# Pooling mixer layer and gated state-space layer over prompt and sample tokens

A Trainium2 kernel in Tile, and a series of changes to it. Each change is traced through the code, then its result is given.

The kernel handles two passes `h`, each of 512 prompt tokens and four samples of eight tokens, laid out in tiles of 128 channels by 544 columns. `layer0` projects, forms windowed means, mixes and gates them, and adds the result to `X`; `layer1` runs a short convolution, a chunked state-space scan and a gated, normalised output projection. `product` takes each fp32 operand as a float32r high and low part and accumulates three matmuls per step in a PSUM tile of the two-slot tag `big`, which an `evac` closure then reads. Halos, scan states and row statistics pass between chunks and passes through SBUF tiles and small DRAM tiles. Tile orders all accesses by their data dependences and by the slots of each tag, and later passes are interleaved with the `finish` closures of earlier ones.

## The inputs

The reference program's inputs, by name, type and shape:

~~~text
x_prompt: float32 [1, 1024, 1024]
x_sample: float32 [8, 8, 1024]
state_pool: float32 [1, 8, 15, 2048]
state_conv: float32 [1, 8, 3, 3072]
state_ssm: float32 [1, 8, 32, 64, 128]
norm_w: float32 [2, 1024]
pool_in_w: float32 [1, 1024, 4096]
pool_mix_w: float32 [1, 4, 512, 512]
pool_scale: float32 [1, 2048]
pool_out_w: float32 [1, 2048, 1024]
ssd_in_w: float32 [1, 1024, 5152]
ssd_conv_w: float32 [1, 4, 3072]
ssd_conv_b: float32 [1, 3072]
ssd_dt_bias: float32 [1, 32]
ssd_A_log: float32 [1, 32]
ssd_D: float32 [1, 32]
ssd_norm_w: float32 [1, 2048]
ssd_out_w: float32 [1, 2048, 1024]
final_norm_w: float32 [1024]
~~~

## The kernel

This version passes the check below.

~~~python
from contextlib import ExitStack
import numpy as np
import concourse.bass as bass
import concourse.tile as tile
from concourse import mybir
from concourse._compat import with_exitstack
F32 = mybir.dt.float32
F32R = mybir.dt.float32r
AF = mybir.ActivationFunctionType
ALU = mybir.AluOpType
PSUM = bass.MemoryType.PSUM
DRAM = bass.MemoryType.DRAM
P = 128
D = 1024
DI = 2048
KT = D // P
NG = 4
NH = 32
HD = 64
NS = 128
LP = 512
NB = 4
LS = 8
SM = NB * LS
T = LP + SM
NC2 = T // 2
TQ = T // 4
HALO = 15
US = HALO + LS
UW = HALO + LP + NB * US
CH = 3
CS = CH + LS
CW = CH + LP + NB * CS
Q = 128
NCH = LP // Q
EPS = 1e-6
WINDOWS = (2, 4, 8, 16)
C_ID = 0
C_ONE = C_ID + 128
C_SMASK = C_ONE + 128
C_FOLD = C_SMASK + SM
C_ROW = C_FOLD + SM
C_COL = C_ROW + NB
C_INV = C_COL + NB * SM
C_END = C_INV + 16
V_NW = 0
V_SC = V_NW + 2 * KT
V_CW = V_SC + 16
V_CB = V_CW + 24 * 4
V_D = V_CB + 24
V_SN = V_D + 16
V_FN = V_SN + 16
V_DB = V_FN + KT
V_AL = V_DB + 1
V_END = V_AL + 1
def constants():
    c = np.zeros((P, C_END), np.float32)
    c[:, C_ID:C_ID + 128] = np.eye(128)
    c[:, C_ONE:C_ONE + 128] = 1.0
    j, i = np.meshgrid(np.arange(SM), np.arange(SM), indexing="ij")
    m = (j <= i) & (j // LS == i // LS)
    for r in range(3):
        c[r * SM:(r + 1) * SM, C_SMASK:C_SMASK + SM] = m
        for b in range(NB):
            c[r * SM + b * LS:r * SM + (b + 1) * LS, C_ROW + b] = 1.0
    for r in range(2):
        c[r * SM:(r + 1) * SM, C_FOLD:C_FOLD + SM] = np.eye(SM)
    for b in range(NB):
        c[:, C_COL + b * SM + b * LS:C_COL + b * SM + (b + 1) * LS] = 1.0
    c[:, C_INV:C_INV + 16] = np.float32(1.0) / np.arange(1, 17, dtype=np.float32)
    return c
@with_exitstack
def pool_ssd_step(ctx, tc, xin, spool, sconv, sssm, w_pin, w_mix, w_pout, w_sin, w_dt, w_sout, params, consts,
                  y_out, pool_p, pool_s, conv_p, conv_s, ssm_p, ssm_s):
    nc = tc.nc
    V, S, G, PE = nc.vector, nc.scalar, nc.gpsimd, nc.tensor
    cp = ctx.enter_context(tc.tile_pool(name="cp", bufs=1))
    wp = ctx.enter_context(tc.tile_pool(name="wp", bufs=2))
    hp = ctx.enter_context(tc.tile_pool(name="hp", bufs=1))
    sp = ctx.enter_context(tc.tile_pool(name="sp", bufs=1))
    big = ctx.enter_context(tc.tile_pool(name="big", bufs=2, space=PSUM))
    sps = ctx.enter_context(tc.tile_pool(name="sps", bufs=1, space=PSUM))
    dp = ctx.enter_context(tc.tile_pool(name="dp", bufs=1, space=DRAM))
    cst = cp.tile([P, C_END], F32, name="cst")
    par = cp.tile([P, V_END], F32, name="par")
    nc.sync.dma_start(out=par, in_=params)
    ident = cst[:, C_ID:C_ID + 128]
    ones = cst[:, C_ONE:C_ONE + 128]
    idr = cp.tile([P, P], F32R, name="idr")
    acol = cp.tile([P, 1], F32, name="acol")
    uc = cp.tile([P, 16, HALO], F32, name="uc")
    cc = cp.tile([P, 24, CH], F32, name="cc")
    x2d = [dp.tile([KT, P, T], F32, name=f"x2d{h}") for h in range(2)]
    rstd = [None, None]
    lowv = [2, 0]
    def pcol(i):
        return par[:, i:i + 1]
    def unit(src, cols=1024):
        raw = wp.tile([P, 1024], F32, name="raw")
        nc.sync.dma_start(out=raw[:, :cols], in_=src)
        hi = wp.tile([P, 1024], F32R, name="whi")
        lo = wp.tile([P, 1024], F32R, name="wlo")
        S.copy(hi[:, :cols], raw[:, :cols])
        eng = V if lowv[0] and lowv[1] % lowv[0] == 0 else G
        lowv[1] += 1
        eng.tensor_tensor(out=lo[:, :cols], in0=raw[:, :cols], in1=hi[:, :cols], op=ALU.subtract)
        return hi, lo
    def product(m, hi, lo, act, kts, width, off, evac):
        for n in range(2):
            cols = slice(n * NC2, (n + 1) * NC2)
            ps = big.tile([P, 512], F32, name="big")[:m, :NC2]
            first = True
            for kt in range(kts):
                wsl = slice(kt * width + off, kt * width + off + m)
                ah, al = act[kt]
                for a, (w, x) in enumerate(((hi, ah), (hi, al), (lo, ah))):
                    PE.matmul(ps, w[:, wsl], x[:, cols], start=first, stop=kt == kts - 1 and a == 2)
                    first = False
            evac(n, ps)
    def half(ap, n):
        return ap[:, n * NC2:(n + 1) * NC2]
    def to_stream(dst, halo, step, r=None):
        def put(out, ps, r):
            if r is None:
                S.copy(out, ps)
            else:
                V.tensor_tensor(out=out, in0=ps, in1=r, op=ALU.mult)
        def seq(x):
            return x.rearrange("p (b l) -> p b l", b=NB)
        def evac(n, ps):
            if n == 0:
                put(dst[:, halo:halo + NC2], ps, None if r is None else r[:, :NC2])
            else:
                k = LP - NC2
                put(dst[:, halo + NC2:halo + LP], ps[:, :k], None if r is None else r[:, NC2:LP])
                v = seq(dst[:, halo + LP:halo + LP + NB * step])
                put(v[:, :, halo:], seq(ps[:, k:]), None if r is None else seq(r[:, LP:]))
        return evac
    def add_total(ps, x, first, last):
        for r in range(4):
            PE.matmul(ps[r * 32:(r + 1) * 32], ones[:, :32], x[:, r * TQ:(r + 1) * TQ], start=first, stop=last)
    def rsqrt(ps, count):
        dts = sp.tile([P, 5, TQ], F32, name="dts")
        v, r, t = (dts[:, k] for k in range(3))
        V.tensor_scalar(out=v, in0=ps, scalar1=1.0 / count, scalar2=EPS, op0=ALU.mult, op1=ALU.add)
        S.activation(out=r, in_=v, func=AF.Sqrt)
        V.reciprocal(out=r, in_=r)
        V.tensor_tensor(out=t, in0=r, in1=r, op=ALU.mult)
        V.tensor_tensor(out=t, in0=t, in1=v, op=ALU.mult)
        V.tensor_scalar(out=t, in0=t, scalar1=-0.5, scalar2=1.5, op0=ALU.mult, op1=ALU.add)
        V.tensor_tensor(out=r, in0=r, in1=t, op=ALU.mult)
        out = hp.tile([P, T], F32, name="rr")
        for n in range(2):
            pr = sps.tile([P, 512], F32, name="tr", bufs=2)[:, :NC2]
            for k in range(2):
                q = n * 2 + k
                PE.matmul(pr[:, k * TQ:(k + 1) * TQ], ident[:, q * 32:q * 32 + 1].broadcast_to([P, P]), r, start=True,
                          stop=True)
            V.tensor_copy(out=half(out, n), in_=pr)
        return out
    def rsqrt_of(acc, count):
        ps = sps.tile([P, 512], F32, name="tr", bufs=2)[:, :TQ]
        add_total(ps, acc, True, True)
        return rsqrt(ps, count)
    def squares(tiles):
        acc = hp.tile([P, T], F32, name="ssq")
        for i, x in enumerate(tiles):
            if i == 0:
                S.activation(out=acc, in_=x, func=AF.Square)
            else:
                sq = sp.tile([P, T], F32, name="sq", bufs=3)
                S.activation(out=sq, in_=x, func=AF.Square)
                G.tensor_tensor(out=acc, in0=acc, in1=sq, op=ALU.add)
        return acc
    def staged(src, d):
        st = sp.tile([P, T], F32, name="sq", bufs=3)
        nc.sync.dma_start(out=st, in_=src[d])
        return st
    def normed(src, r, layer):
        act = []
        for d in range(KT):
            st = staged(src, d)
            V.tensor_tensor(out=st, in0=st, in1=r, op=ALU.mult)
            ah = hp.tile([P, T], F32R, name=f"ah{d}")
            al = hp.tile([P, T], F32R, name=f"al{d}")
            w = pcol(V_NW + layer * KT + d)
            S.activation(out=ah, in_=st, func=AF.Copy, scale=w)
            V.scalar_tensor_tensor(out=al, in0=st, scalar=w, in1=ah, op0=ALU.mult, op1=ALU.subtract)
            act.append((ah, al))
        return act
    def raw_act(X):
        act = []
        for d in range(KT):
            ah = hp.tile([P, T], F32R, name=f"ah{d}")
            al = hp.tile([P, T], F32R, name=f"al{d}")
            w = pcol(V_NW + d)
            S.activation(out=ah, in_=X[d], func=AF.Copy, scale=w)
            V.scalar_tensor_tensor(out=al, in0=X[d], scalar=w, in1=ah, op0=ALU.mult, op1=ALU.subtract)
            act.append((ah, al))
        return act
    def split(x, tag, t, scale=None):
        hl = sp.tile([P, 2, T], F32R, name=f"{tag}{t}")
        h, lo = hl[:, 0], hl[:, 1]
        if scale is None:
            S.copy(h, x)
            G.tensor_tensor(out=lo, in0=x, in1=h, op=ALU.subtract)
        else:
            S.activation(out=h, in_=x, func=AF.Copy, scale=scale)
            V.scalar_tensor_tensor(out=lo, in0=x, scalar=scale, in1=h, op0=ALU.mult, op1=ALU.subtract)
        return h, lo
    def project(src, act, u, evac):
        hi, lo = unit(src[u])
        product(P, hi, lo, act, KT, P, 0, evac)
    def silu_part(src, act, u, t, r=None):
        z = sp.tile([P, T], F32, name=f"z{t}")
        def evac(n, ps):
            if r is not None:
                V.tensor_tensor(out=half(z, n), in0=ps, in1=half(r, n), op=ALU.mult)
                ps = half(z, n)
            S.activation(out=half(z, n), in_=ps, func=AF.Silu)
        project(src, act, u, evac)
        return z
    def out_units(src, g, y, sink):
        for dpair in range(4):
            hi, lo = unit(src[g * 4 + dpair])
            for dd in range(2):
                product(P, hi, lo, y, 4, 256, dd * P, sink(dpair * 2 + dd))
    def layer0(h, act, pending, nxt, X=None, rs=None):
        def get_x():
            for d in range(KT):
                X[d] = hp.tile([P, T], F32, name=f"X{d}")
                nc.sync.dma_start(out=X[d], in_=xin[h, d])
        def u_part(g):
            tiles = []
            for t in range(4):
                m = g * 4 + t
                u = sp.tile([P, UW], F32, name="u", bufs=2)
                if h == 0:
                    G.memset(u[:, :HALO], 0.0)
                else:
                    G.tensor_copy(out=u[:, :HALO], in_=uc[:, m])
                nc.sync.dma_start(out=u[:, HALO + LP:], in_=spool[h, m])
                project(w_pin, act, m, to_stream(u, HALO, US, rs))
                us = u[:, HALO + LP:].rearrange("p (b l) -> p b l", b=NB)
                nc.sync.dma_start(out=pool_s[h, m], in_=u[:, HALO + LP:])
                G.tensor_copy(out=uc[:, m], in_=u[:, LP:LP + HALO])
                w = WINDOWS[g]
                s, k, i = u, 1, 0
                while k < w:
                    lo = HALO if 2 * k == w else 2 * k - 1
                    n = sp.tile([P, UW], F32, name=f"win{i % 2}")
                    V.tensor_tensor(out=n[:, lo:], in0=s[:, lo:], in1=s[:, lo - k:UW - k], op=ALU.add)
                    s, k, i = n, 2 * k, i + 1
                p = sp.tile([P, T], F32, name="sq", bufs=3)
                V.scalar_tensor_tensor(out=p[:, :LP], in0=s[:, HALO:HALO + LP], scalar=1.0 / w,
                                       in1=u[:, HALO:HALO + LP], op0=ALU.mult, op1=ALU.subtract)
                ss = s[:, HALO + LP:].rearrange("p (b l) -> p b l", b=NB)
                V.scalar_tensor_tensor(out=p[:, LP:].rearrange("p (b l) -> p b l", b=NB), in0=ss[:, :, HALO:],
                                       scalar=1.0 / w, in1=us[:, :, HALO:], op0=ALU.mult, op1=ALU.subtract)
                if h == 0:
                    V.tensor_tensor(out=p[:, :w - 1], in0=s[:, HALO:HALO + w - 1],
                                    in1=cst[:, C_INV:C_INV + w - 1], op=ALU.mult)
                    V.tensor_tensor(out=p[:, :w - 1], in0=p[:, :w - 1], in1=u[:, HALO:HALO + w - 1],
                                    op=ALU.subtract)
                tiles.append(split(p, "p", t))
            return tiles
        def z_part(g):
            return [silu_part(w_pin, act, 16 + g * 4 + t, t, rs) for t in range(4)]
        def mix_part(g, p, z):
            tiles = []
            for mp in range(2):
                hi, lo = unit(w_mix[g * 2 + mp])
                for tt in range(2):
                    t = mp * 2 + tt
                    y = z[t]
                    def gate(n, ps):
                        V.scalar_tensor_tensor(out=half(y, n), in0=ps, scalar=pcol(V_SC + g * 4 + t),
                                               in1=half(z[t], n), op0=ALU.mult, op1=ALU.mult)
                    product(P, hi, lo, p, 4, 256, tt * P, gate)
                    tiles.append(split(y, "y", t))
            return tiles
        def sink(d):
            return lambda n, ps: V.tensor_tensor(out=half(X[d], n), in0=half(X[d], n), in1=ps, op=ALU.add)
        p0 = u_part(0)
        if pending:
            pending()
        if X is None:
            X = {}
            get_x()
        z0 = z_part(0)
        p1 = u_part(1)
        y0 = mix_part(0, p0, z0)
        z1 = z_part(1)
        p2 = u_part(2)
        out_units(w_pout, 0, y0, sink)
        y1 = mix_part(1, p1, z1)
        z2 = z_part(2)
        p3 = u_part(3)
        out_units(w_pout, 1, y1, sink)
        y2 = mix_part(2, p2, z2)
        z3 = z_part(3)
        nact = nxt()
        out_units(w_pout, 2, y2, sink)
        y3 = mix_part(3, p3, z3)
        if h == 1:
            nc.sync.dma_start(out=pool_p, in_=uc)
        def finish():
            out_units(w_pout, 3, y3, sink)
            for d in range(KT):
                nc.sync.dma_start(out=x2d[h][d], in_=X[d])
            rstd[h] = rsqrt_of(squares([X[d] for d in range(KT)]), D)
        return finish, nact
    acd = [dp.tile([NCH, NH, Q], F32, name=f"acd{h}") for h in range(2)]
    ecd = [dp.tile([NCH, NH, Q], F32, name=f"ecd{h}") for h in range(2)]
    d1 = [dp.tile([4, P, LS], F32, name=f"d1{h}") for h in range(2)]
    asd = [dp.tile([NH, SM], F32, name=f"asd{h}") for h in range(2)]
    esd = [dp.tile([NH, SM], F32, name=f"esd{h}") for h in range(2)]
    hsd = dp.tile([NG, 2, P, 2 * P], F32, name="hsd")
    hst = {}
    xpair = [None]
    def dt_part(h, act):
        hi, lo = unit(w_dt, KT * NH)
        dts = sp.tile([P, 5, TQ], F32, name="dts")
        v, e, s, q, ac = (dts[:, k] for k in range(5))
        b = par[:NH, V_DB:V_DB + 1]
        def put(c, o, ps):
            n = ps.shape[1]
            V.tensor_scalar(out=v[c * NH:(c + 1) * NH, o:o + n], in0=ps, scalar1=b, scalar2=None, op0=ALU.add)
        def evac(n, ps):
            t0 = n * NC2
            for c in range(NCH):
                lo_, hi_ = max(c * Q, t0), min((c + 1) * Q, t0 + NC2)
                if lo_ < hi_:
                    put(c, lo_ - c * Q, ps[:, lo_ - t0:hi_ - t0])
            if n == 1:
                for c in range(NB):
                    put(c, Q, ps[:, LP - t0 + c * LS:LP - t0 + (c + 1) * LS])
        product(NH, hi, lo, act, KT, NH, 0, evac)
        V.scalar_tensor_tensor(out=e, in0=v, scalar=-1.0, in1=v, op0=ALU.mult, op1=ALU.min)
        S.activation(out=e, in_=e, func=AF.Exp)
        V.tensor_scalar(out=q, in0=e, scalar1=2.0, scalar2=None, op0=ALU.add)
        V.reciprocal(out=q, in_=q)
        V.tensor_tensor(out=s, in0=e, in1=q, op=ALU.mult)
        V.tensor_tensor(out=e, in0=s, in1=s, op=ALU.mult)
        V.tensor_scalar(out=q, in0=e, scalar1=1.0 / 17, scalar2=None, op0=ALU.mult)
        for n in range(7, 0, -1):
            V.scalar_tensor_tensor(out=q, in0=q, scalar=1.0 / (2 * n + 1), in1=e, op0=ALU.add, op1=ALU.mult)
        V.scalar_tensor_tensor(out=q, in0=q, scalar=1.0, in1=s, op0=ALU.add, op1=ALU.mult)
        V.tensor_scalar(out=v, in0=v, scalar1=0.0, scalar2=None, op0=ALU.max)
        dt, a, ea, de = v, e, s, q
        V.scalar_tensor_tensor(out=dt, in0=q, scalar=2.0, in1=v, op0=ALU.mult, op1=ALU.add)
        V.tensor_scalar(out=a, in0=dt, scalar1=acol, scalar2=None, op0=ALU.mult)
        for sl in (slice(0, Q), slice(Q, TQ)):
            V.tensor_tensor_scan(out=ac[:, sl], data0=ones[:, :sl.stop - sl.start], data1=a[:, sl], initial=0.0,
                                 op0=ALU.mult, op1=ALU.add)
            S.activation(out=de[:, sl], in_=ac[:, sl], func=AF.Exp, scale=-1.0, bias=ac[:, sl.stop - 1:sl.stop])
        S.activation(out=ea, in_=ac, func=AF.Exp)
        V.tensor_tensor(out=de, in0=de, in1=dt, op=ALU.mult)
        nc.sync.dma_start(out=acd[h].rearrange("c h i -> (c h) i"), in_=ac[:, :Q])
        nc.sync.dma_start(out=ecd[h].rearrange("c h i -> (c h) i"), in_=ea[:, :Q])
        for k, x in enumerate((ac, dt, de, ea)):
            nc.sync.dma_start(out=d1[h][k], in_=x[:, Q:])
        cd = sp.tile([P, 2, P], F32, name="cd")
        V.tensor_scalar(out=cd[:, 0], in0=ident, scalar1=ea[:, Q - 1:Q], scalar2=None, op0=ALU.mult)
        V.tensor_scalar(out=cd[:, 1], in0=ident, scalar1=ea[:, TQ - 1:TQ], scalar2=None, op0=ALU.mult)
        pc = sps.tile([P, 2 * P], F32, name="tr", bufs=2)
        PE.matmul(pc, ones, cd.rearrange("p a b -> p (a b)"), start=True, stop=True)
        cdb = sp.tile([P, (NCH + NB) * NH], F32, name="cdb")
        S.copy(cdb, pc)
        nat = sp.tile([P, 3, P], F32, name="nat")
        pt = sps.tile([P, 3, P], F32, name="tr", bufs=2)
        for k, x in enumerate((ac, dt, de)):
            PE.transpose(pt[:, k], x[:, :Q], ident)
        S.mul(nat[:, 0], pt[:, 0], -1.0)
        S.copy(nat[:, 1:], pt[:, 1:])
        d2 = sp.tile([NH, 4, NB, LS], F32, name="d2")
        for k in range(4):
            nc.sync.dma_start(out=d2[:, k], in_=d1[h][k].rearrange("(b h) l -> h b l", b=NB))
        nc.sync.dma_start(out=asd[h], in_=d2[:, 0].rearrange("h b l -> h (b l)"))
        nc.sync.dma_start(out=esd[h], in_=d2[:, 3].rearrange("h b l -> h (b l)"))
        d3 = sp.tile([NH, 3, 3, SM], F32, name="cd")
        for k in range(3):
            G.tensor_copy(out=d3[:, k], in_=d2[:, k:k + 1].rearrange("h k b l -> h k (b l)").broadcast_to([NH, 3, SM]))
        sat = sp.tile([3 * SM, 3, NH], F32, name="sat")
        pt = sps.tile([P, 3, NH], F32, name="tr", bufs=2)
        for k in range(3):
            PE.transpose(pt[:3 * SM, k], d3[:, k].rearrange("p r s -> p (r s)"), ident[:NH, :NH])
        S.mul(sat[:, 0], pt[:3 * SM, 0], -1.0)
        S.copy(sat[:, 1:], pt[:3 * SM, 1:])
        return nat, sat, cdb
    def conv_part(h, act, g, j):
        ti = g * 4 + j if j < 4 else 16 + (j - 4) * 4 + g
        x = sp.tile([P, UW], F32, name="u", bufs=2)
        if h == 0:
            G.memset(x[:, :CH], 0.0)
        else:
            G.tensor_copy(out=x[:, :CH], in_=cc[:, ti])
        nc.sync.dma_start(out=x[:, CH + LP:CW], in_=sconv[h, ti])
        project(w_sin, act, 16 + ti, to_stream(x, CH, CS))
        nc.sync.dma_start(out=conv_s[h, ti], in_=x[:, CH + LP:CW])
        G.tensor_copy(out=cc[:, ti], in_=x[:, LP:LP + CH])
        n = CW - CH
        a = sp.tile([P, UW], F32, name=f"win{j % 2}")
        S.activation(out=a[:, :n], in_=x[:, :n], func=AF.Identity, scale=pcol(V_CW + ti * 4), bias=pcol(V_CB + ti))
        for k in range(1, 4):
            V.scalar_tensor_tensor(out=a[:, :n], in0=x[:, k:k + n], scalar=pcol(V_CW + ti * 4 + k),
                                   in1=a[:, :n], op0=ALU.mult, op1=ALU.add)
        if j < 4:
            if j % 2 == 0:
                xpair[0] = sp.tile([P, 2, T], F32, name=f"p{2 + j // 2}")
            o = xpair[0][:, j % 2]
        else:
            o = sp.tile([P, T], F32, name="sq", bufs=3)
        th = sp.tile([P, UW], F32, name="u", bufs=2)
        S.activation(out=th[:, :n], in_=a[:, :n], func=AF.Tanh)
        V.scalar_tensor_tensor(out=o[:, :LP], in0=th[:, :LP], scalar=1.0, in1=a[:, :LP], op0=ALU.add, op1=ALU.mult)
        def seq(v):
            return v[:, CH + LP:CH + LP + NB * CS].rearrange("p (b l) -> p b l", b=NB)[:, :, :LS]
        V.scalar_tensor_tensor(out=o[:, LP:].rearrange("p (b l) -> p b l", b=NB), in0=seq(th), scalar=1.0, in1=seq(a),
                               op0=ALU.add, op1=ALU.mult)
        return xpair[0] if j < 4 else split(o, "pq"[g % 2], j - 4)
    def three(ps, ah, al, bh, bl):
        for a, (w, x) in enumerate(((ah, bh), (ah, bl), (al, bh))):
            PE.matmul(ps, w, x, start=a == 0, stop=a == 2)
    def ssd_common(B, C):
        Bh, Bl = B
        Ch, Cl = C
        out = []
        for c in range(NCH):
            cs = slice(c * Q, (c + 1) * Q)
            pb = sps.tile([P, 2, NS], F32R, name="tr", bufs=2)
            PE.transpose(pb[:, 0], Bh[:, cs], idr)
            PE.transpose(pb[:, 1], Bl[:, cs], idr)
            Bn = sp.tile([P, 2, NS], F32R, name="Bn", bufs=NCH)
            S.copy(Bn, pb)
            pS = sps.tile([P, Q], F32, name="tr", bufs=2)
            three(pS, Bh[:, cs], Bl[:, cs], Ch[:, cs], Cl[:, cs])
            Sm = sp.tile([P, 1, Q], F32, name="Sm", bufs=NCH)
            S.copy(Sm[:, 0], pS)
            out.append((Bn, Sm))
        return out
    def ssd(h, g, q, x, C, com, nat, cdb):
        Ch, Cl = C
        for c in range(NCH):
            cs = slice(c * Q, (c + 1) * Q)
            Bn, Sm = com[c]
            if True:
                h0 = g * 8 + q * 4
                bA = sp.tile([P, 4, Q], F32, name="bA", bufs=2)
                nc.sync.dma_start(out=bA, in_=acd[h][c:c + 1, h0:h0 + 4].broadcast_to([P, 4, Q]))
                G.affine_select(out=bA, in_=bA, pattern=[[0, 4], [1, Q]], compare_op=ALU.is_ge, fill=-1e30, base=0,
                                channel_multiplier=-1)
                L = sp.tile([P, 4, Q], F32, name="L", bufs=2)
                for e in range(4):
                    S.activation(out=L[:, e], in_=bA[:, e], func=AF.Exp, bias=nat[:, 0, c * NH + h0 + e:c * NH + h0 + e + 1])
                V.tensor_tensor(out=L, in0=L, in1=Sm.broadcast_to([P, 4, Q]), op=ALU.mult)
                Wh = sp.tile([P, 4, Q], F32R, name="Wh", bufs=1)
                Wl = sp.tile([P, 4, Q], F32R, name="Wl", bufs=1)
                S.copy(Wh, L)
                V.tensor_tensor(out=Wl, in0=L, in1=Wh, op=ALU.subtract)
                px = sps.tile([P, 2 * P], F32, name="tr", bufs=2)
                for k in range(2):
                    PE.transpose(px[:, k * P:(k + 1) * P], x[:, k, cs], ident)
                xd = sp.tile([P, 2, 2 * P], F32, name="xd")
                for k in range(2):
                    V.tensor_tensor(out=xd[:, k].rearrange("p (e d) -> p e d", e=4),
                                    in0=px.rearrange("p (e d) -> p e d", e=4),
                                    in1=nat[:, 1 + k, c * NH + h0:c * NH + h0 + 4, None].broadcast_to([P, 4, HD]), op=ALU.mult)
                xh = sp.tile([P, 2, 2 * P], F32R, name="xh", bufs=2)
                xl = sp.tile([P, 2, 2 * P], F32R, name="xl", bufs=2)
                S.copy(xh, xd)
                V.tensor_tensor(out=xl, in0=xd, in1=xh, op=ALU.subtract)
                pd = sps.tile([P, 2, 2, Q], F32, name="dg")
                for k in range(2):
                    sl = slice(k * P, (k + 1) * P)
                    three(pd[:, k], xh[:, 0, sl], xl[:, 0, sl], Wh[:, 2 * k:2 * k + 2], Wl[:, 2 * k:2 * k + 2])
                for k in range(2):
                    S.activation(out=x[:, k, cs], in_=x[:, k, cs], func=AF.Copy, scale=pcol(V_D + g * 4 + q * 2 + k))
                for r in range(2):
                    rs = slice(r * 64, (r + 1) * 64)
                    V.tensor_tensor(out=x[rs, :, cs], in0=x[rs, :, cs], in1=pd[rs, :, r], op=ALU.add)
                prev = hst.get((g, q))
                if prev is not None:
                    bE = sp.tile([P, 2, Q], F32, name="bE", bufs=2)
                    ev = ecd[h][c:c + 1, h0:h0 + 4].rearrange("c (k r) i -> c r k i", r=2)
                    for r in range(2):
                        nc.sync.dma_start(out=bE[r * 64:(r + 1) * 64], in_=ev[:, r].broadcast_to([64, 2, Q]))
                    po = sps.tile([P, 2, Q], F32, name="of")
                    hf, hh, hl = prev
                    for k in range(2):
                        sl = slice(k * P, (k + 1) * P)
                        three(po[:, k], hh[:, sl], hl[:, sl], Ch[:, cs], Cl[:, cs])
                    y = sp.tile([P, 2, Q], F32, name="yt", bufs=1)
                    V.tensor_tensor(out=y, in0=po, in1=bE, op=ALU.mult)
                    G.tensor_tensor(out=x[:, :, cs], in0=x[:, :, cs], in1=y, op=ALU.add)
                pst = sps.tile([P, 2 * P], F32, name="stt")
                three(pst, Bn[:, 0], Bn[:, 1], xh[:, 1], xl[:, 1])
                last = h == 1 and c == NCH - 1
                if prev is None:
                    hf = sp.tile([P, 2 * P], F32, name=f"hf{q}")
                    S.copy(hf, pst)
                else:
                    hv = hf.rearrange("p (e d) -> p e d", e=4)
                    G.tensor_tensor(out=hv, in0=hv, in1=cdb[:, c * NH + h0:c * NH + h0 + 4, None].broadcast_to([P, 4, HD]),
                                    op=ALU.mult)
                    V.tensor_tensor(out=hf, in0=hf, in1=pst, op=ALU.add)
                if last:
                    nc.sync.dma_start(out=ssm_p[g, q], in_=hf)
                else:
                    if c < NCH - 1:
                        hh = sp.tile([P, 2 * P], F32R, name=f"hh{q}", bufs=1)
                        hl = sp.tile([P, 2 * P], F32R, name=f"hl{q}", bufs=1)
                        S.copy(hh, hf)
                        V.tensor_tensor(out=hl, in0=hf, in1=hh, op=ALU.subtract)
                        hst[g, q] = (hf, hh, hl)
                    else:
                        nc.sync.dma_start(out=hsd[g, q], in_=hf)
    def reload(g, q):
        if True:
            hf = sp.tile([P, 2 * P], F32, name=f"hf{q}")
            nc.sync.dma_start(out=hf, in_=hsd[g, q])
            hh = sp.tile([P, 2 * P], F32R, name=f"hh{q}", bufs=1)
            hl = sp.tile([P, 2 * P], F32R, name=f"hl{q}", bufs=1)
            S.copy(hh, hf)
            V.tensor_tensor(out=hl, in0=hf, in1=hh, op=ALU.subtract)
            hst[g, q] = (hf, hh, hl)
    def sample_common(B, C):
        Bh, Bl = B
        Ch, Cl = C
        ss = slice(LP, T)
        K3 = 3 * SM
        bd = sp.tile([P, 8, SM], F32R, name="bd")
        bh, bl = Bh[:, None, ss], Bl[:, None, ss]
        S.copy(bd[:, 0:3], bh.broadcast_to([P, 3, SM]))
        S.copy(bd[:, 3:4], bl)
        S.copy(bd[:, 4:5], bh)
        S.copy(bd[:, 5:8], bl.broadcast_to([P, 3, SM]))
        bf = bd.rearrange("p r s -> p (r s)")
        pb = sps.tile([P, NS], F32R, name="tr", bufs=2)
        PE.transpose(pb[:K3], bf[:, 2 * SM:5 * SM], idr)
        Bm = sp.tile([K3, NB, NS], F32R, name="Bm")
        for b in range(NB):
            V.tensor_scalar(out=Bm[:, b], in0=pb[:K3], scalar1=cst[:K3, C_ROW + b:C_ROW + b + 1], scalar2=None,
                            op0=ALU.mult)
        Cm = sp.tile([P, NB, 2, SM], F32R, name="Cm")
        cm = cst[:, C_COL:C_COL + NB * SM].rearrange("p (b s) -> p b s", b=NB)
        for r, x in enumerate((Ch, Cl)):
            G.tensor_tensor(out=Cm[:, :, r], in0=x[:, None, ss].broadcast_to([P, NB, SM]), in1=cm, op=ALU.mult)
        pS = sps.tile([P, SM], F32, name="tr", bufs=2)
        three(pS[:K3], bf[:, 0:K3], bf[:, 5 * SM:8 * SM], Ch[:, ss], Cl[:, ss])
        Sm = sp.tile([K3, 1, SM], F32, name="Ss")
        V.tensor_tensor(out=Sm[:, 0], in0=pS[:K3], in1=cst[:K3, C_SMASK:C_SMASK + SM], op=ALU.mult)
        return Bm, Cm, Sm
    def ssd_sample(h, g, q, x, com, sat, cdb):
        Bm, Cm, Sm = com
        ss = slice(LP, T)
        K3 = 3 * SM
        if True:
            h0 = g * 8 + q * 4
            bA = sp.tile([P, 4, Q], F32, name="bA", bufs=2)
            bA = bA[:K3, :, :SM]
            nc.sync.dma_start(out=bA, in_=asd[h][None, h0:h0 + 4].broadcast_to([K3, 4, SM]))
            L = sp.tile([P, 4, Q], F32, name="L", bufs=2)
            L = L.rearrange("p a b -> p (a b)")[:K3, :4 * SM].rearrange("p (a b) -> p a b", a=4)
            for e in range(4):
                V.tensor_scalar(out=L[:, e], in0=bA[:, e], scalar1=sat[:, 0, h0 + e:h0 + e + 1], scalar2=0.0,
                                op0=ALU.add, op1=ALU.min)
            S.activation(out=L, in_=L, func=AF.Exp)
            V.tensor_tensor(out=L, in0=L, in1=Sm.broadcast_to([K3, 4, SM]), op=ALU.mult)
            W3 = sp.tile([K3, 4, SM], F32R, name="W3", bufs=2)
            S.copy(W3, L)
            r1 = slice(SM, 2 * SM)
            V.tensor_tensor(out=W3[r1], in0=L[r1], in1=W3[r1], op=ALU.subtract)
            px = sps.tile([P, 2 * P], F32, name="tr", bufs=2)
            for k in range(2):
                xr = sp.tile([P, 3, SM], F32, name="xr", bufs=2)
                V.tensor_copy(out=xr, in_=x[:, k, None, ss].broadcast_to([P, 3, SM]))
                PE.transpose(px[:K3, k * P:(k + 1) * P], xr.rearrange("p r s -> p (r s)"), ident)
            xd = sp.tile([P, 2, 2 * P], F32, name="xd")
            xd = xd[:K3]
            for k in range(2):
                V.tensor_tensor(out=xd[:, k].rearrange("p (e d) -> p e d", e=4),
                                in0=px[:K3].rearrange("p (e d) -> p e d", e=4),
                                in1=sat[:, 1 + k, h0:h0 + 4, None].broadcast_to([K3, 4, HD]), op=ALU.mult)
            xh = sp.tile([P, 2, 2 * P], F32R, name="xh", bufs=2)
            xh = xh[:K3]
            S.copy(xh, xd)
            r2 = slice(2 * SM, 3 * SM)
            V.tensor_tensor(out=xh[r2], in0=xd[r2], in1=xh[r2], op=ALU.subtract)
            pd = sps.tile([P, 2, 2, SM], F32, name="dg")
            for k in range(2):
                PE.matmul(pd[:, k], xh[:, 0, k * P:(k + 1) * P], W3[:, 2 * k:2 * k + 2], start=True, stop=True)
            pn = sps.tile([P, 2 * P], F32, name="of")
            for b in range(NB):
                hs = sp.tile([P, 2 * P], F32, name="hs", bufs=2)
                nc.sync.dma_start(out=hs, in_=sssm[h, g, q, b])
                sh = sp.tile([P, 2 * P], F32R, name="sh")
                sl_ = sp.tile([P, 2 * P], F32R, name="sl")
                S.copy(sh, hs)
                G.tensor_tensor(out=sl_, in0=hs, in1=sh, op=ALU.subtract)
                lc = Cm[:, b].rearrange("p r s -> p (r s)")
                PE.matmul(pn[:2 * SM], lc, sh, start=b == 0, stop=False)
                PE.matmul(pn[:2 * SM], lc, sl_, start=False, stop=b == NB - 1)
                pst = sps.tile([P, 2 * P], F32, name="stt")
                PE.matmul(pst, Bm[:, b], xh[:, 1], start=True, stop=True)
                ho = sp.tile([P, 2 * P], F32, name="ho", bufs=2)
                cb = (NCH + b) * NH + h0
                G.tensor_tensor(out=ho.rearrange("p (e d) -> p e d", e=4), in0=hs.rearrange("p (e d) -> p e d", e=4),
                                in1=cdb[:, cb:cb + 4, None].broadcast_to([P, 4, HD]), op=ALU.mult)
                V.tensor_tensor(out=ho, in0=ho, in1=pst, op=ALU.add)
                nc.sync.dma_start(out=ssm_s[h, g, q, b], in_=ho)
            yn = sp.tile([P, 2, 2 * P], F32, name="xd")[:2 * SM, 0]
            S.copy(yn, pn[:2 * SM])
            po = sps.tile([P, 2, SM], F32, name="of")
            for k in range(2):
                PE.matmul(po[:, k], yn[:, k * P:(k + 1) * P], cst[:2 * SM, C_FOLD:C_FOLD + SM], start=True, stop=True)
            bE = sp.tile([P, 2, Q], F32, name="bE", bufs=2)
            bE = bE[:, :, :SM]
            ev = esd[h][None, h0:h0 + 4].rearrange("c (k r) i -> c r k i", r=2)
            for r in range(2):
                nc.sync.dma_start(out=bE[r * 64:(r + 1) * 64], in_=ev[:, r].broadcast_to([64, 2, SM]))
            y = sp.tile([P, 2, Q], F32, name="yt", bufs=1)
            y = y[:, :, :SM]
            V.tensor_tensor(out=y, in0=po, in1=bE, op=ALU.mult)
            for k in range(2):
                S.activation(out=x[:, k, ss], in_=x[:, k, ss], func=AF.Copy, scale=pcol(V_D + g * 4 + q * 2 + k))
            for r in range(2):
                rs = slice(r * 64, (r + 1) * 64)
                V.tensor_tensor(out=x[rs, :, ss], in0=x[rs, :, ss], in1=pd[rs, :, r], op=ALU.add)
            G.tensor_tensor(out=x[:, :, ss], in0=x[:, :, ss], in1=y, op=ALU.add)
    def twice_silu(act, u, t):
        z = sp.tile([P, T], F32, name=f"z{t}")
        def evac(n, ps):
            S.activation(out=half(z, n), in_=ps, func=AF.Tanh, scale=0.5)
            V.scalar_tensor_tensor(out=half(z, n), in0=half(z, n), scalar=1.0, in1=ps, op0=ALU.add, op1=ALU.mult)
        project(w_sin, act, u, evac)
        return z
    def head(h, act):
        dts = dt_part(h, act)
        x = {j: conv_part(h, act, 0, j) for j in (4, 5, 0, 1)}
        return dts, x
    def layer1(h, act, started, pending, nxt):
        A = {}
        ssq = [None]
        after = None
        (nat, sat, cdb), xbc = started
        def sink_for(g):
            def sink(d):
                if g == 0:
                    A[d] = hp.tile([P, T], F32, name=f"X{d}")
                    return lambda n, ps: S.copy(half(A[d], n), ps)
                return lambda n, ps: V.tensor_tensor(out=half(A[d], n), in0=half(A[d], n), in1=ps, op=ALU.add)
            return sink
        def gated(g, t, x, z):
            V.scalar_tensor_tensor(out=x, in0=x, scalar=0.5, in1=z, op0=ALU.mult, op1=ALU.mult)
            if ssq[0] is None:
                ssq[0] = hp.tile([P, T], F32, name="ssq")
                S.activation(out=ssq[0], in_=x, func=AF.Square)
            else:
                sq = sp.tile([P, T], F32, name="sq", bufs=3)
                S.activation(out=sq, in_=x, func=AF.Square)
                G.tensor_tensor(out=ssq[0], in0=ssq[0], in1=sq, op=ALU.add)
            return split(x, "y", t, scale=pcol(V_SN + g * 4 + t))
        ys = {}
        for g in range(NG):
            B, C = xbc[4], xbc[5]
            last = g == NG - 1
            def gate(g, t):
                return twice_silu(act, g * 4 + t, t)
            def quad(q):
                x = xbc[2 * q]
                if h == 1:
                    reload(g, q)
                ssd(h, g, q, x, C, com, nat, cdb)
                ssd_sample(h, g, q, x, scom, sat, cdb)
            com = ssd_common(B, C)
            scom = sample_common(B, C)
            quad(0)
            for j in (2, 3):
                xbc[j] = conv_part(h, act, g, j)
            quad(1)
            z = [gate(g, t) for t in range(4 if last else 2)]
            if last and nxt is not None:
                nact = nxt()
            if g == 0:
                pending()
            else:
                out_units(w_sout, g - 1, ys[g - 1], sink_for(g - 1))
            y = [gated(g, t, xbc[t][:, t % 2], z[t]) for t in range(2)]
            if not last:
                z += [gate(g, t) for t in range(2, 4)]
            xb = xbc
            if not last:
                xbc = {j: conv_part(h, act, g + 1, j) for j in (4, 5, 0, 1)}
            elif nxt is not None:
                after = nact, head(1, nact)
            y += [gated(g, t, xb[t][:, t % 2], z[t]) for t in range(2, 4)]
            ys[g] = y
        if h == 1:
            nc.sync.dma_start(out=conv_p, in_=cc)
        def finish():
            ry = rsqrt_of(ssq[0], DI)
            for d in range(KT):
                V.tensor_tensor(out=A[d], in0=A[d], in1=ry, op=ALU.mult)
                st = staged(x2d[h], d)
                G.tensor_tensor(out=A[d], in0=A[d], in1=st, op=ALU.add)
            def sink(d):
                def evac(n, ps):
                    t = sp.tile([P, T], F32, name="sq", bufs=3)[:, :NC2]
                    V.tensor_tensor(out=t, in0=ps, in1=half(ry, n), op=ALU.mult)
                    V.tensor_tensor(out=half(A[d], n), in0=half(A[d], n), in1=t, op=ALU.add)
                return evac
            out_units(w_sout, NG - 1, ys[NG - 1], sink)
            ps = sps.tile([P, 512], F32, name="stt")[:, :TQ]
            for d in range(KT):
                sq = sp.tile([P, T], F32, name="sq", bufs=3)
                S.activation(out=sq, in_=A[d], func=AF.Square)
                add_total(ps, sq, d == 0, d == KT - 1)
            rf = rsqrt(ps, D)
            for d in range(KT):
                V.scalar_tensor_tensor(out=A[d], in0=A[d], scalar=pcol(V_FN + d), in1=rf, op0=ALU.mult, op1=ALU.mult)
                nc.sync.dma_start(out=y_out[h, d], in_=A[d])
        return finish, after
    X = {}
    for d in range(KT):
        X[d] = hp.tile([P, T], F32, name=f"X{d}")
        nc.sync.dma_start(out=X[d], in_=xin[0, d])
    nc.sync.dma_start(out=cst, in_=consts)
    S.copy(idr, ident)
    V.tensor_scalar(out=par[:, V_CW:V_D], in0=par[:, V_CW:V_D], scalar1=0.5, scalar2=None, op0=ALU.mult)
    S.activation(out=acol, in_=par[:, V_AL:V_AL + 1], func=AF.Exp)
    V.tensor_scalar(out=acol, in0=acol, scalar1=-1.0, scalar2=None, op0=ALU.mult)
    act = raw_act(X)
    rs = rsqrt_of(squares([X[d] for d in range(KT)]), D)
    def second():
        return normed(xin[1], rsqrt_of(squares(staged(xin[1], d) for d in range(KT)), D), 0)
    fin, act = layer0(0, act, None, second, X, rs)
    lowv[0] = 2
    fin, act = layer0(1, act, fin, lambda: normed(x2d[0], rstd[0], 1))
    lowv[0] = 0
    started = head(0, act)
    fin, (act, started) = layer1(0, act, started, fin, lambda: normed(x2d[1], rstd[1], 1))
    fin, _ = layer1(1, act, started, fin, None)
    fin()
def _lay(x):
    c = np.ascontiguousarray
    f = {k: np.asarray(v) for k, v in x.items()}
    a = {}
    xp, xs = f["x_prompt"][0], f["x_sample"]
    xin = np.empty((2, KT, P, T), np.float32)
    for h in range(2):
        xin[h, :, :, :LP] = xp[h * LP:(h + 1) * LP].T.reshape(KT, P, LP)
        xin[h, :, :, LP:] = xs[h * NB:(h + 1) * NB].reshape(SM, D).T.reshape(KT, P, SM)
    a["xin"] = xin
    sp = np.zeros((2, 16, P, NB, US), np.float32)
    sp[..., :HALO] = f["state_pool"][0].reshape(2, NB, HALO, 16, P).transpose(0, 3, 4, 1, 2)
    a["spool"] = sp.reshape(2, 16, P, NB * US)
    sc = np.zeros((2, 24, P, NB, CS), np.float32)
    sc[..., :CH] = f["state_conv"][0].reshape(2, NB, CH, 24, P).transpose(0, 3, 4, 1, 2)
    a["sconv"] = sc.reshape(2, 24, P, NB * CS)
    ss = f["state_ssm"][0].reshape(2, NB, NG, 2, 4 * HD, NS)
    a["sssm"] = c(ss.transpose(0, 2, 3, 1, 5, 4))
    def cols(w, n):
        return c(w.reshape(KT, P, -1, n).transpose(2, 1, 0, 3)).reshape(-1, P, KT * n)
    def pairs(w, k):
        return c(w.reshape(k, 4, P, -1, 256).transpose(0, 3, 2, 1, 4)).reshape(-1, P, 1024)
    a["w_pin"] = cols(f["pool_in_w"][0], P)
    a["w_mix"] = pairs(f["pool_mix_w"][0], NG)
    a["w_pout"] = pairs(f["pool_out_w"][0], NG)
    a["w_sin"] = cols(f["ssd_in_w"][0][:, :40 * P], P)
    a["w_dt"] = cols(f["ssd_in_w"][0][:, 40 * P:], NH)[0]
    a["w_sout"] = pairs(f["ssd_out_w"][0], NG)
    v = np.zeros((P, V_END), np.float32)
    v[:, V_NW:V_NW + 16] = f["norm_w"].reshape(16, P).T
    v[:, V_SC:V_SC + 16] = f["pool_scale"].reshape(16, P).T
    v[:, V_CW:V_CW + 96] = f["ssd_conv_w"][0].reshape(4, 24, P).transpose(2, 1, 0).reshape(P, 96)
    v[:, V_CB:V_CB + 24] = f["ssd_conv_b"].reshape(24, P).T
    v[:, V_D:V_D + 16] = np.repeat(f["ssd_D"][0], HD).reshape(16, P).T
    v[:, V_SN:V_SN + 16] = f["ssd_norm_w"].reshape(16, P).T
    v[:, V_FN:V_FN + 8] = f["final_norm_w"].reshape(8, P).T
    v[:NH, V_DB] = f["ssd_dt_bias"][0]
    v[:, V_AL] = np.tile(f["ssd_A_log"][0], NCH)
    a["params"] = v
    a["consts"] = constants()
    return a
_OUTS = {
    "y_out": (2, KT, P, T), "pool_p": (P, 16, HALO), "pool_s": (2, 16, P, NB * US), "conv_p": (P, 24, CH),
    "conv_s": (2, 24, P, NB * CS), "ssm_p": (NG, 2, P, 2 * P), "ssm_s": (2, NG, 2, NB, P, 2 * P),
}
def _unlay(r):
    c = np.ascontiguousarray
    y = r["y_out"]
    yp = y[..., :LP].transpose(0, 3, 1, 2).reshape(1, 2 * LP, D)
    ys = y[..., LP:].transpose(0, 3, 1, 2).reshape(2 * NB, LS, D)
    pp = r["pool_p"].transpose(2, 1, 0).reshape(1, 1, HALO, DI)
    ps = r["pool_s"].reshape(2, 16, P, NB, US)[..., LS:].transpose(0, 3, 4, 1, 2).reshape(1, 2 * NB, HALO, DI)
    cv = r["conv_p"].transpose(2, 1, 0).reshape(1, 1, CH, 24 * P)
    cs = r["conv_s"].reshape(2, 24, P, NB, CS)[..., LS:].transpose(0, 3, 4, 1, 2).reshape(1, 2 * NB, CH, 24 * P)
    sp = r["ssm_p"].transpose(0, 1, 3, 2).reshape(1, 1, NH, HD, NS)
    ss = r["ssm_s"].transpose(0, 3, 1, 2, 5, 4).reshape(1, 2 * NB, NH, HD, NS)
    return tuple(c(o) for o in (yp, ys, pp, ps, cv, cs, sp, ss))
def kernel(**inputs):
    import concourse.bacc as _bacc
    from concourse.bass_utils import run_bass_kernel_spmd as _run
    nc = _bacc.Bacc("TRN2", target_bir_lowering=False, num_devices=1)
    arrays, args = {}, {}
    for name, a in _lay(inputs).items():
        arrays[f"in_{name}_dram"] = a
        args[name] = nc.dram_tensor(f"in_{name}_dram", a.shape, mybir.dt.from_np(a.dtype), kind="ExternalInput").ap()
    for name, shape in _OUTS.items():
        args[name] = nc.dram_tensor(f"out_{name}_dram", shape, F32, kind="ExternalOutput").ap()
    with tile.TileContext(nc, schedule_with_timeline_sim=True) as tc:
        pool_ssd_step(tc, **args)
    r = _run(nc, [arrays], core_ids=[0])
    return _unlay({name: r.results[0][f"out_{name}_dram"] for name in _OUTS})
~~~

## The check

Each version is built for the chip and then run in the instruction-level simulator with its race detector on. The run must end, and the outputs must be finite and agree with the reference within bounds. A version can fail by a data race (a PSUM bank conflict among them), a semaphore race, a deadlock, NaN or inf, wrong values, a read of memory that it has not written, or a refusal by the build. The simulator fills memory that was never written with NaN and refuses most reads of bytes that still belong to an earlier tile. Tile gives a tile its slot at its first write; tiles of one tag take their slots in the order in which the code first writes them, while other ready work may be reordered; a deadlock over slots is found when the kernel is built.

## Change 1, to the kernel above

~~~diff
--- before.py
+++ after.py
@@ -401,7 +401,7 @@
         G.tensor_copy(out=cc[:, ti], in_=x[:, LP:LP + CH])
         n = CW - CH
         a = sp.tile([P, UW], F32, name=f"win{j % 2}")
-        S.activation(out=a[:, :n], in_=x[:, :n], func=AF.Identity, scale=pcol(V_CW + ti * 4), bias=pcol(V_CB + ti))
+        S.activation(out=a[:, :n], in_=x[:, :n], func=AF.Copy, scale=pcol(V_CW + ti * 4))
         for k in range(1, 4):
             V.scalar_tensor_tensor(out=a[:, :n], in0=x[:, k:k + n], scalar=pcol(V_CW + ti * 4 + k),
                                    in1=a[:, :n], op0=ALU.mult, op1=ALU.add)
@@ -628,13 +628,6 @@
                 rs = slice(r * 64, (r + 1) * 64)
                 V.tensor_tensor(out=x[rs, :, ss], in0=x[rs, :, ss], in1=pd[rs, :, r], op=ALU.add)
             G.tensor_tensor(out=x[:, :, ss], in0=x[:, :, ss], in1=y, op=ALU.add)
-    def twice_silu(act, u, t):
-        z = sp.tile([P, T], F32, name=f"z{t}")
-        def evac(n, ps):
-            S.activation(out=half(z, n), in_=ps, func=AF.Tanh, scale=0.5)
-            V.scalar_tensor_tensor(out=half(z, n), in0=half(z, n), scalar=1.0, in1=ps, op0=ALU.add, op1=ALU.mult)
-        project(w_sin, act, u, evac)
-        return z
     def head(h, act):
         dts = dt_part(h, act)
         x = {j: conv_part(h, act, 0, j) for j in (4, 5, 0, 1)}
@@ -666,7 +659,7 @@
             B, C = xbc[4], xbc[5]
             last = g == NG - 1
             def gate(g, t):
-                return twice_silu(act, g * 4 + t, t)
+                return silu_part(w_sin, act, g * 4 + t, t)
             def quad(q):
                 x = xbc[2 * q]
                 if h == 1:
~~~

The change computes the first conv tap with AF.Copy and no bias operand, deletes `twice_silu`, and has `gate` call `silu_part` while `gated` keeps its 0.5 factor. Two things are to be checked: whether the product formed in `gated` has the reference's scale once `ry` from `ssq` is applied, and whether the sum in `a` that reaches AF.Tanh includes every term of the convolution, the `V_CB` column among them.

`silu_part` with `r` left at `None` writes AF.Silu of the PSUM tile into `z`, where `twice_silu` wrote (tanh(v/2) + 1)·v, which is twice that. `gated` still multiplies by `scalar=0.5`, so `x` becomes half the scan output times silu. `ssq` squares this same `x`, and the `split` that feeds the projection reads it too. The sum falls to a quarter, `rsqrt` makes `ry` twice as large, and the half cancels apart from the weight of `EPS`, 1e-6. The first place holds.

The setup line halves columns `V_CW:V_D`, the taps and the bias. The new instruction on `a` has `scale=pcol(V_CW + ti * 4)` and nothing else, and the three `V.scalar_tensor_tensor` steps add taps 1 to 3. No instruction in `conv_part` now reads `pcol(V_CB + ti)`, the column that `_lay` fills from `ssd_conv_b`. So AF.Tanh sees half the tap sum alone, and `(th + 1) * a` is silu without the bias.

That holds for all 24 tiles: the head inputs, `B` and `C`. `ssm_p`, `ssm_s` and `y_out` are built from them and come out wrong.

Verdict: it gives wrong values.

Result: the version gave wrong values.

~~~text
output 0 (1, 1024, 1024): relative error 5.285e-02 (under 2e-2 is asked for); farthest at (0, 141, 746): -3.466059446334839 for -4.2719035148620605
output 1 (8, 8, 1024): relative error 4.210e-02 (under 2e-2 is asked for); farthest at (4, 5, 746): -3.7241761684417725 for -4.403565406799316
output 2 (1, 1, 15, 2048): relative error 4.337e-07 (under 2e-2 is asked for); farthest at (0, 0, 14, 1299): 2.2167704105377197 for 2.2167673110961914
output 3 (1, 8, 15, 2048): relative error 3.191e-07 (under 2e-2 is asked for); farthest at (0, 2, 8, 18): -2.5153675079345703 for -2.515364170074463
output 4 (1, 1, 3, 3072): relative error 6.253e-07 (under 2e-2 is asked for); farthest at (0, 0, 1, 2041): -1.8168914318084717 for -1.8168957233428955
[cut]
~~~

## Change 2, to the kernel above

~~~diff
--- before.py
+++ after.py
@@ -401,7 +401,7 @@
         G.tensor_copy(out=cc[:, ti], in_=x[:, LP:LP + CH])
         n = CW - CH
         a = sp.tile([P, UW], F32, name=f"win{j % 2}")
-        S.activation(out=a[:, :n], in_=x[:, :n], func=AF.Identity, scale=pcol(V_CW + ti * 4), bias=pcol(V_CB + ti))
+        S.activation(out=a[:, :n], in_=x[:, :n], func=AF.Copy, scale=pcol(V_CW + ti * 4))
         for k in range(1, 4):
             V.scalar_tensor_tensor(out=a[:, :n], in0=x[:, k:k + n], scalar=pcol(V_CW + ti * 4 + k),
                                    in1=a[:, :n], op0=ALU.mult, op1=ALU.add)
@@ -411,13 +411,11 @@
             o = xpair[0][:, j % 2]
         else:
             o = sp.tile([P, T], F32, name="sq", bufs=3)
-        th = sp.tile([P, UW], F32, name="u", bufs=2)
-        S.activation(out=th[:, :n], in_=a[:, :n], func=AF.Tanh)
-        V.scalar_tensor_tensor(out=o[:, :LP], in0=th[:, :LP], scalar=1.0, in1=a[:, :LP], op0=ALU.add, op1=ALU.mult)
-        def seq(v):
-            return v[:, CH + LP:CH + LP + NB * CS].rearrange("p (b l) -> p b l", b=NB)[:, :, :LS]
-        V.scalar_tensor_tensor(out=o[:, LP:].rearrange("p (b l) -> p b l", b=NB), in0=seq(th), scalar=1.0, in1=seq(a),
-                               op0=ALU.add, op1=ALU.mult)
+        b = pcol(V_CB + ti)
+        S.activation(out=o[:, :LP], in_=a[:, :LP], func=AF.Silu, bias=b)
+        S.activation(out=o[:, LP:].rearrange("p (b l) -> p b l", b=NB),
+                     in_=a[:, CH + LP:CH + LP + NB * CS].rearrange("p (b l) -> p b l", b=NB)[:, :, :LS],
+                     func=AF.Silu, bias=b)
         return xpair[0] if j < 4 else split(o, "pq"[g % 2], j - 4)
     def three(ps, ah, al, bh, bl):
         for a, (w, x) in enumerate(((ah, bh), (ah, bl), (al, bh))):
@@ -628,13 +626,6 @@
                 rs = slice(r * 64, (r + 1) * 64)
                 V.tensor_tensor(out=x[rs, :, ss], in0=x[rs, :, ss], in1=pd[rs, :, r], op=ALU.add)
             G.tensor_tensor(out=x[:, :, ss], in0=x[:, :, ss], in1=y, op=ALU.add)
-    def twice_silu(act, u, t):
-        z = sp.tile([P, T], F32, name=f"z{t}")
-        def evac(n, ps):
-            S.activation(out=half(z, n), in_=ps, func=AF.Tanh, scale=0.5)
-            V.scalar_tensor_tensor(out=half(z, n), in0=half(z, n), scalar=1.0, in1=ps, op0=ALU.add, op1=ALU.mult)
-        project(w_sin, act, u, evac)
-        return z
     def head(h, act):
         dts = dt_part(h, act)
         x = {j: conv_part(h, act, 0, j) for j in (4, 5, 0, 1)}
@@ -652,7 +643,7 @@
                 return lambda n, ps: V.tensor_tensor(out=half(A[d], n), in0=half(A[d], n), in1=ps, op=ALU.add)
             return sink
         def gated(g, t, x, z):
-            V.scalar_tensor_tensor(out=x, in0=x, scalar=0.5, in1=z, op0=ALU.mult, op1=ALU.mult)
+            V.tensor_tensor(out=x, in0=x, in1=z, op=ALU.mult)
             if ssq[0] is None:
                 ssq[0] = hp.tile([P, T], F32, name="ssq")
                 S.activation(out=ssq[0], in_=x, func=AF.Square)
@@ -666,7 +657,7 @@
             B, C = xbc[4], xbc[5]
             last = g == NG - 1
             def gate(g, t):
-                return twice_silu(act, g * 4 + t, t)
+                return silu_part(w_sin, act, g * 4 + t, t)
             def quad(q):
                 x = xbc[2 * q]
                 if h == 1:
@@ -727,7 +718,6 @@
         nc.sync.dma_start(out=X[d], in_=xin[0, d])
     nc.sync.dma_start(out=cst, in_=consts)
     S.copy(idr, ident)
-    V.tensor_scalar(out=par[:, V_CW:V_D], in0=par[:, V_CW:V_D], scalar1=0.5, scalar2=None, op0=ALU.mult)
     S.activation(out=acol, in_=par[:, V_AL:V_AL + 1], func=AF.Exp)
     V.tensor_scalar(out=acol, in0=acol, scalar1=-1.0, scalar2=None, op0=ALU.mult)
     act = raw_act(X)
~~~

The change replaces the tanh forms of SiLU in `conv_part` and the gate with AF.Silu, moves the conv bias into that activation, and removes the 0.5 factors on `par` and in `gated`. Two things are to be checked: whether taps and bias from `par` each enter the Silu argument once at full scale, and whether `gated` multiplies `x` by a `z` of the scale the reference needs.

`par` is now written only by its DMA, so taps and bias keep full scale. `a` is tap 0 by AF.Copy with a scale, then taps 1 to 3 added in place over `n = CW - CH` = 556 columns. The Trainium skill's page "ScalarE: Activation LUTs" gives ACTIVATE as func(scale·in + bias), so AF.Silu with `bias=b` takes the tap sum plus `V_CB` once. The old form, `(th + 1) * a` on halved values, is the same silu.

The two activations fill `o[:, :LP]`, 512 columns, and `o[:, LP:]`, four runs of eight. The last sample run reads `a` from column 515 + 33 to 555, inside the 556 written. The `th` tile is gone, so tag `u` carries fewer tiles.

`gate` calls `silu_part` on the same `w_sin` unit, `g * 4 + t`, and with `r` at `None` its `evac` writes both halves of `z` as silu. The old product was 0.5·x·(2·silu); `V.tensor_tensor` now forms x·silu, the same value, so `ssq` and `ry` also keep their scale.

Verdict: it passes the check.

Result: the version passed the check.

## Change 3, to the kernel above

~~~diff
--- before.py
+++ after.py
@@ -159,7 +159,7 @@
             V.tensor_copy(out=half(out, n), in_=pr)
         return out
     def rsqrt_of(acc, count):
-        ps = sps.tile([P, 512], F32, name="tr", bufs=2)[:, :TQ]
+        ps = big.tile([P, 512], F32, name="big")[:, :TQ]
         add_total(ps, acc, True, True)
         return rsqrt(ps, count)
     def squares(tiles):
~~~

The change moves the PSUM tile `ps` in `rsqrt_of` from the `tr` tag of `sps` to the `big` tag that `product` uses. Two things are to be checked: whether the `big` slots, taken in code order by `rsqrt_of` and `product`, are always released without a cycle of waits, and whether `add_total` writes all of `ps` that `rsqrt` reads.

`big` has two slots. Each `product` takes one per half, and its `evac` is the only reader. `ps` is read once, by the first `V.tensor_scalar` of `rsqrt`, which writes into the one `dts` slot, last held by an `rsqrt` or `dt_part` printed earlier. Apart from its slot, the write of `ps` needs a finished `acc`. `rsqrt_of` runs six times: in setup, in `second` and in four `finish` calls.

`acc` must not wait for a product behind `ps`. Setup squares `X` as loaded; each `finish` sums tiles completed by products printed above the call. Waiting on later code occurs only where `u_part(g + 1)` splits into the one-slot tags `p0` to `p3` before `mix_part(g)` has read them, keeping `sq` slots meanwhile. No call stands there: `second` follows `mix_part(2)`, which frees the `p` slots for `u_part(3)`, and in `layer0` `pending()` follows `u_part(0)`, whose `p` slots the earlier `mix_part(3)` frees; in `layer1` the `p` and `q` tiles that a write replaces are read by code printed before it. `gate` writes in `z[t]` and needs no `sq` slot. No cycle forms.

`add_total` writes partitions `r * 32` to `(r + 1) * 32` for r = 0 to 3, each over `TQ` = 136 columns. That is all 128 partitions of the slice `rsqrt` reads.

Verdict: it passes the check.

Result: the version passed the check.

## Change 4, on top of change 2

~~~diff
--- before.py
+++ after.py
@@ -718,6 +718,7 @@
         nc.sync.dma_start(out=X[d], in_=xin[0, d])
     nc.sync.dma_start(out=cst, in_=consts)
     S.copy(idr, ident)
+    V.tensor_scalar(out=par[:, V_CW:V_D], in0=par[:, V_CW:V_D], scalar1=0.5, scalar2=None, op0=ALU.mult)
     S.activation(out=acol, in_=par[:, V_AL:V_AL + 1], func=AF.Exp)
     V.tensor_scalar(out=acol, in0=acol, scalar1=-1.0, scalar2=None, op0=ALU.mult)
     act = raw_act(X)
~~~

The change puts back the instruction that multiplies columns `V_CW` to `V_D` of `par` by 0.5 during setup. Two things are to be checked: whether this write to `par` is ordered before every read of those columns, and whether the taps and bias that `conv_part` reads give AF.Silu an argument at the scale the reference uses.

`par` is filled by one DMA, and the restored `V.tensor_scalar` reads and writes columns `V_CW:V_D` in setup. Every `conv_part` call is traced after it, so Tile orders the tap and bias reads behind this write. The columns below `V_CW` and from `V_D` up are not touched. The order is sound.

In the version it starts from, `conv_part` has no tanh form left that needs halved values. `a` becomes half the tap sum, `b = pcol(V_CB + ti)` is half the bias, and AF.Silu gets (s + b)/2 in place of s + b. Silu is not linear: for an argument of 2 the reference has 1.762, while silu(1) is 0.731; for -2 it has -0.238, against -0.269. No constant factor repairs that.

All 24 tiles pass through these lines, so the head inputs, `B` and `C` are wrong on entry to `ssd` and `ssd_sample`. `ssm_p` and `ssm_s` store products of them without any normalisation. `ry` could remove only a common factor, so `y_out` is wrong as well.

Verdict: it gives wrong values.

Result: the version gave wrong values.

~~~text
output 0 (1, 1024, 1024): relative error 5.291e-01 (under 2e-2 is asked for); farthest at (0, 864, 32): 4.39652156829834 for -5.95145845413208
output 1 (8, 8, 1024): relative error 4.011e-01 (under 2e-2 is asked for); farthest at (0, 4, 791): -6.455060958862305 for 0.27426478266716003
output 2 (1, 1, 15, 2048): relative error 4.337e-07 (under 2e-2 is asked for); farthest at (0, 0, 14, 1299): 2.2167704105377197 for 2.2167673110961914
output 3 (1, 8, 15, 2048): relative error 3.191e-07 (under 2e-2 is asked for); farthest at (0, 2, 8, 18): -2.5153675079345703 for -2.515364170074463
output 4 (1, 1, 3, 3072): relative error 6.253e-07 (under 2e-2 is asked for); farthest at (0, 0, 1, 2041): -1.8168914318084717 for -1.8168957233428955
[cut]
~~~

## Change 5, on top of change 2

~~~diff
--- before.py
+++ after.py
@@ -159,7 +159,7 @@
             V.tensor_copy(out=half(out, n), in_=pr)
         return out
     def rsqrt_of(acc, count):
-        ps = sps.tile([P, 512], F32, name="tr", bufs=2)[:, :TQ]
+        ps = big.tile([P, 512], F32, name="big")[:, :TQ]
         add_total(ps, acc, True, True)
         return rsqrt(ps, count)
     def squares(tiles):
@@ -272,7 +272,7 @@
                 hi, lo = unit(w_mix[g * 2 + mp])
                 for tt in range(2):
                     t = mp * 2 + tt
-                    y = z[t]
+                    y = sp.tile([P, T], F32, name="sq", bufs=3)
                     def gate(n, ps):
                         V.scalar_tensor_tensor(out=half(y, n), in0=ps, scalar=pcol(V_SC + g * 4 + t),
                                                in1=half(z[t], n), op0=ALU.mult, op1=ALU.mult)
@@ -626,6 +626,13 @@
                 rs = slice(r * 64, (r + 1) * 64)
                 V.tensor_tensor(out=x[rs, :, ss], in0=x[rs, :, ss], in1=pd[rs, :, r], op=ALU.add)
             G.tensor_tensor(out=x[:, :, ss], in0=x[:, :, ss], in1=y, op=ALU.add)
+    def twice_silu(act, u, t):
+        z = sp.tile([P, T], F32, name=f"z{t}")
+        def evac(n, ps):
+            S.activation(out=half(z, n), in_=ps, func=AF.Tanh, scale=0.5)
+            V.scalar_tensor_tensor(out=half(z, n), in0=half(z, n), scalar=1.0, in1=ps, op0=ALU.add, op1=ALU.mult)
+        project(w_sin, act, u, evac)
+        return z
     def head(h, act):
         dts = dt_part(h, act)
         x = {j: conv_part(h, act, 0, j) for j in (4, 5, 0, 1)}
~~~

The change takes `ps` in `rsqrt_of` from the `big` tag, writes the gate result of `mix_part` to a new `sq` tile instead of `z[t]`, and defines `twice_silu` without a caller. Two things are to be checked: whether each `sq` tile `y` is fully written and keeps its slot through `split`, and whether `rsqrt_of` and `product` share the `big` slots without a cycle of waits.

`gate` writes both halves of `y`, 272 columns each, before `split` reads all 544. The slot is the harder matter. `layer0` prints `p1 = u_part(1)` before `y0 = mix_part(0, p0, z0)`. Tags `p0` to `p3` have one slot each, held by the tiles of `u_part(0)` until `mix_part(0)` has read them. The splits in `u_part(1)` therefore wait, and its tiles `p` for t = 0, 1 and 2 keep all three `sq` slots. The `p` of t = 3 waits for a fourth, and every `y` stands behind it in the tag's order.

In `big`, the setup `ps` of `rsqrt_of` is read by `rsqrt` and released. The first product of `mix_part(0)` then fills both slots, n = 0 and n = 1, and each needs `gate` to write `y`. The next product gets no slot, yet all four products read all four `p` tiles.

The circle closes: `p0` waits for the products, they for `big`, `gate` for `sq`, and `sq` for the split into `p0`. `finish` never runs, so the `X{d}` loads of `get_x` wait for ever too.

Verdict: it deadlocks.

Result: the version deadlocked.

~~~text
DeadlockException: Deadlock detected!
Tile X0_4410 (needed by I-4411, InstDMACopy from kernel.py::232) is waiting for a slot of tag 'X0' (without tag= or offset=, a tile's tag is its name) of pool 'hp' (bufs=1); all of that tag's slots are held by X0_95.
Tile X1_4412 (needed by I-4413, InstDMACopy from kernel.py::232) is waiting for a slot of tag 'X1' (without tag= or offset=, a tile's tag is its name) of pool 'hp' (bufs=1); all of that tag's slots are held by X1_97.
Tile X2_4414 (needed by I-4415, InstDMACopy from kernel.py::232) is waiting for a slot of tag 'X2' (without tag= or offset=, a tile's tag is its name) of pool 'hp' (bufs=1); all of that tag's slots are held by X2_99.
[cut]
~~~

## Change 6, on top of change 2

~~~diff
--- before.py
+++ after.py
@@ -159,7 +159,7 @@
             V.tensor_copy(out=half(out, n), in_=pr)
         return out
     def rsqrt_of(acc, count):
-        ps = sps.tile([P, 512], F32, name="tr", bufs=2)[:, :TQ]
+        ps = big.tile([P, 512], F32, name="big")[:, :TQ]
         add_total(ps, acc, True, True)
         return rsqrt(ps, count)
     def squares(tiles):
~~~

The change allocates the PSUM tile `ps` in `rsqrt_of` under the `big` tag instead of the `tr` tag of `sps`. Two things are to be checked: whether the four matmuls of `add_total` write every partition and column of `ps` that `rsqrt` reads, and whether `ps` can get and release its `big` slot among the tiles of `product` without a cycle of waits.

`add_total` issues four matmuls with `ones[:, :32]`, for r = 0 to 3, into partitions `r * 32` to `(r + 1) * 32` and `TQ` = 136 columns. Together they write the whole 128 by 136 slice that `rsqrt` reads. Each has `start=True`; by the Trainium skill's page "PSUM — Partial Sum Buffer" that clears status bits only in the quadrants it writes, so the four do not disturb one another.

`ps` is released after one read, the `V.tensor_scalar` into `v`, and a `product` tile after its `evac`. What remains is whether `acc` can need a product queued behind `ps`. `second` stands after `mix_part(2)`, which frees the `p` tags for the splits of `u_part(3)` and so the `sq` slots that `squares` uses. The `finish` calls of `layer0` square `X` after `out_units(w_pout, 3, y3, sink)`, and the first of them runs after a `u_part(0)` whose `p` slots the earlier `mix_part(3)` frees; those of `layer1` take an `ssq` that the last `gated` completed. Setup needs only loads.

`gate` in `mix_part` writes into `z[t]` and takes no `sq` slot. Every wait of `ps`, and the wait of its reader for the one `dts` slot, points to code printed earlier, so its turn comes.

Verdict: it passes the check.

Result: the version passed the check.

## Change 7, to the kernel above

~~~diff
--- before.py
+++ after.py
@@ -401,7 +401,7 @@
         G.tensor_copy(out=cc[:, ti], in_=x[:, LP:LP + CH])
         n = CW - CH
         a = sp.tile([P, UW], F32, name=f"win{j % 2}")
-        S.activation(out=a[:, :n], in_=x[:, :n], func=AF.Identity, scale=pcol(V_CW + ti * 4), bias=pcol(V_CB + ti))
+        S.activation(out=a[:, :n], in_=x[:, :n], func=AF.Copy, scale=pcol(V_CW + ti * 4))
         for k in range(1, 4):
             V.scalar_tensor_tensor(out=a[:, :n], in0=x[:, k:k + n], scalar=pcol(V_CW + ti * 4 + k),
                                    in1=a[:, :n], op0=ALU.mult, op1=ALU.add)
@@ -652,7 +652,7 @@
                 return lambda n, ps: V.tensor_tensor(out=half(A[d], n), in0=half(A[d], n), in1=ps, op=ALU.add)
             return sink
         def gated(g, t, x, z):
-            V.scalar_tensor_tensor(out=x, in0=x, scalar=0.5, in1=z, op0=ALU.mult, op1=ALU.mult)
+            V.tensor_tensor(out=x, in0=x, in1=z, op=ALU.mult)
             if ssq[0] is None:
                 ssq[0] = hp.tile([P, T], F32, name="ssq")
                 S.activation(out=ssq[0], in_=x, func=AF.Square)
~~~

The change computes the first conv tap with AF.Copy and no bias operand, and replaces the 0.5-scaled product in `gated` with a plain multiply. Two things are to be checked: whether the argument of AF.Tanh in `conv_part` includes the `V_CB` bias the reference adds, and whether the product of `x` and the `z` from `twice_silu` has the reference's scale once `ry` from `ssq` is applied.

Setup halves columns `V_CW:V_D`, so `conv_part` relies on `a` being half of taps plus bias; `(th + 1) * a` is then silu of the full sum. The new first instruction is AF.Copy with `scale=pcol(V_CW + ti * 4)` and no bias operand. The loop over k = 1 to 3 reads only tap columns. `pcol(V_CB + ti)`, which `_lay` fills from `ssd_conv_b`, is now read by no instruction of `conv_part`, so the argument of AF.Tanh is half the tap sum and lacks the bias.

`z` from `twice_silu` is (tanh(v/2) + 1)·v, twice silu, and `gated` now multiplies without 0.5, so `x` is twice the reference product. `ssq` becomes four times as large and `ry` half, and `split` feeds the same doubled `x` to the projection. The factor cancels apart from `EPS`, so this place holds.

The bias does not cancel, because it sits inside the nonlinearity. All 24 tiles lose it: head inputs, `B` and `C`. The states in `ssm_p` and `ssm_s`, and `y_out` after them, get wrong values.

Verdict: it gives wrong values.

Result: the version gave wrong values.

~~~text
output 0 (1, 1024, 1024): relative error 5.285e-02 (under 2e-2 is asked for); farthest at (0, 141, 746): -3.4660561084747314 for -4.2719035148620605
output 1 (8, 8, 1024): relative error 4.210e-02 (under 2e-2 is asked for); farthest at (4, 5, 746): -3.724174976348877 for -4.403565406799316
output 2 (1, 1, 15, 2048): relative error 4.337e-07 (under 2e-2 is asked for); farthest at (0, 0, 14, 1299): 2.2167704105377197 for 2.2167673110961914
output 3 (1, 8, 15, 2048): relative error 3.191e-07 (under 2e-2 is asked for); farthest at (0, 2, 8, 18): -2.5153675079345703 for -2.515364170074463
output 4 (1, 1, 3, 3072): relative error 6.253e-07 (under 2e-2 is asked for); farthest at (0, 0, 1, 2041): -1.8168914318084717 for -1.8168957233428955
[cut]
~~~
